# A change to a kernel

A Trainium2 kernel in Tile. Each change is traced through the code before it is run; then its result is given, and at the end why.

## The inputs

From the reference program:

~~~python
D_MODEL = 2048
BATCH = 1
SEQ = 1024
DEPTH = 1
GRID_W = 64
CTX_LEN = 256
N_MIXERS = 2
N_HEADS = 16
HEAD_DIM = D_MODEL // N_HEADS
NA_MAX_ROWS = 8
NA_COLS = 16
CONV_WIDTH = 3
N_EXPERTS = 16
EC_FACTOR = 2
D_FF_EXPERT = D_MODEL // 2
N_MOD = 6
RMS_EPS = 1e-6
NEG_INF = -1e30
N_CONV_LAYERS = (DEPTH + N_MIXERS - 1) // N_MIXERS
N_NA_LAYERS = DEPTH // N_MIXERS
kernel_name = "hybrid_shortconv_natten_ecmoe_dit"
_drawn_inputs = setup_inputs
def setup_inputs(seed: int = 0) -> dict:
    key = jax.random.key(seed)
    ks = jax.random.split(key, 20)
    D, F, E = D_MODEL, D_FF_EXPERT, N_EXPERTS
    nrm = jax.random.normal
    return {
        'x': nrm(ks[0], (BATCH, SEQ, D), jnp.float32),
        'c': nrm(ks[1], (BATCH, D), jnp.float32),
        'ctx': nrm(ks[2], (BATCH, CTX_LEN, D), jnp.float32),
        'c_ctx': nrm(ks[3], (D,), jnp.float32),
        'w_ada': nrm(ks[4], (DEPTH, D, N_MOD * D), jnp.float32) * (0.5 * D ** -0.5),
        'b_ada': nrm(ks[5], (DEPTH, N_MOD * D), jnp.float32) * 0.01,
        'norm_g': 1.0 + 0.02 * nrm(ks[6], (DEPTH, 2, D), jnp.float32),
        'conv_w_in': nrm(ks[7], (N_CONV_LAYERS, D, 3 * D), jnp.float32) * D ** -0.5,
        'conv_w': nrm(ks[8], (N_CONV_LAYERS, CONV_WIDTH, D), jnp.float32) * CONV_WIDTH ** -0.5,
        'conv_w_out': nrm(ks[9], (N_CONV_LAYERS, D, D), jnp.float32) * D ** -0.5,
        'attn_w_qkv': nrm(ks[10], (N_NA_LAYERS, D, 3 * D), jnp.float32) * D ** -0.5,
        'attn_w_out': nrm(ks[11], (N_NA_LAYERS, D, D), jnp.float32) * D ** -0.5,
        'attn_rpb': 0.1 * nrm(ks[12], (N_NA_LAYERS, N_HEADS, 2 * NA_MAX_ROWS - 1, 2 * NA_COLS - 1), jnp.float32),
        'w_router': nrm(ks[13], (DEPTH, D, E), jnp.float32) * D ** -0.5,
        'w1': nrm(ks[14], (DEPTH, E, D, F), jnp.float32) * D ** -0.5,
        'w3': nrm(ks[15], (DEPTH, E, D, F), jnp.float32) * D ** -0.5,
        'w2': nrm(ks[16], (DEPTH, E, F, D), jnp.float32) * F ** -0.5,
        'final_g': 1.0 + 0.02 * nrm(ks[17], (D,), jnp.float32),
    }
def setup_inputs(seed=0):
    import zlib
    import numpy as np
    out = dict(_drawn_inputs(seed))
    spreads = {}
    factors = {'b_ada': 3.645, 'norm_g': 3.933, 'final_g': 2.823}
    for name, (base, spread) in spreads.items():
        noise = np.random.default_rng([zlib.crc32(name.encode()), seed]).standard_normal(out[name].shape)
        drawn = base * np.exp(spread * noise) if base else spread * noise
        out[name] = __import__('jax').numpy.asarray(drawn.astype(out[name].dtype))
    for name, factor in factors.items():
        out[name] = (out[name] * factor).astype(out[name].dtype)
    return out
~~~

## The kernel

This version passes the check below. Parts that the changes do not touch are left out, as marked.

~~~python
from contextlib import ExitStack
import concourse.bass as bass
import concourse.tile as tile
from concourse import mybir
from concourse._compat import with_exitstack
F32 = mybir.dt.float32
F32R = mybir.dt.float32r
BF16 = mybir.dt.bfloat16
I32 = mybir.dt.int32
AF = mybir.ActivationFunctionType
OP = mybir.AluOpType
AX = mybir.AxisListType
P = 128
N = 1024
D = 2048
E = 16
F = 1024
CAP = 128
NC_ = N // P
KD = D // P
KF = F // P
EPS = 1e-6
NSLOT = 36
NPART = 10
def dram(t, offset, *dims):
    return bass.AP(tensor=t.tensor, offset=t.offset + offset, ap=[list(d) for d in dims])
@with_exitstack
def hybrid_layer(ctx: ExitStack, tc: tile.TileContext, x, c, w_ada, b_ada, norm_g, w_in, w_conv, w_out,
# ... lines 29 to 32 left out
    consts = ctx.enter_context(tc.tile_pool(name="consts", bufs=1))
    slots = ctx.enter_context(tc.tile_pool(name="slots", bufs=NSLOT))
    scratch = ctx.enter_context(tc.tile_pool(name="scratch", bufs=1, space=bass.MemoryType.DRAM))
    psum = ctx.enter_context(tc.tile_pool(name="psum", bufs=2, space=bass.MemoryType.PSUM))
    ctx.enter_context(tc.manual_schedule())
    def slot(dtype=F32, name="s"):
        return slots.tile([P, 1024], dtype, name=name, tag="s")
    def part(name):
        return slots.tile([P, 1024], F32R, name=name, tag="p", bufs=NPART)
    def acc_bank():
        return psum.tile([P, 512], F32, name="acc", tag="acc", bufs=6)
    def tr_bank():
        return psum.tile([P, 512], F32, name="tr", tag="tr", bufs=2)
    mm = nc.tensor.matmul
    def v3(t, b=128):
        return t.rearrange("p (a b) -> p a b", b=b)
    def split(raw, hi=None, lo=None):
        hi = part("hi") if hi is None else hi
        lo = part("lo") if lo is None else lo
        nc.scalar.copy(hi, raw)
        nc.vector.tensor_sub(lo, raw, hi.bitcast(F32))
        return hi, lo
    def rsqrt(y, v):
        nc.gpsimd.tensor_tensor(y, v, mhalf.to_broadcast([P, v.shape[1]]), op=OP.pow)
    ident = consts.tile([P, P], F32, name="ident")
    iot = consts.tile([P, P], F32, name="iot")
    nc.gpsimd.iota(iot, pattern=[[1, P]], base=0, channel_multiplier=-1, allow_small_or_imprecise_dtypes=True)
    nc.vector.tensor_scalar(ident, iot, 0.0, None, op0=OP.is_equal)
    before = consts.tile([P, P], BF16, name="before")
    nc.vector.tensor_scalar(before, iot, 0.0, None, op0=OP.is_gt)
    ones_b = consts.tile([P, P], BF16, name="ones_b")
    nc.vector.memset(ones_b, 1.0)
    ones = consts.tile([P, 1], F32, name="ones")
    nc.vector.memset(ones, 1.0)
    mhalf = consts.tile([P, 1], F32, name="mhalf")
    nc.vector.memset(mhalf, -0.5)
    slot_ids = iot
    nc.gpsimd.iota(slot_ids, pattern=[[1, P]], base=0, channel_multiplier=0, allow_small_or_imprecise_dtypes=True)
    work = ctx.enter_context(ExitStack())
    wp = work.enter_context(tc.tile_pool(name="work", bufs=2))
    rows = slot(name="rows")[:, :P]
    nc.scalar.dma_start(rows[0:16], dram(c, 0, [P, 16], [1, P]))
    nc.scalar.dma_start(rows[16:48], dram(norm_g, 0, [P, 32], [1, P]))
    nc.scalar.dma_start(rows[48:96], dram(w_conv, 0, [P, 48], [1, P]))
    nc.scalar.dma_start(rows[96:128], dram(b_ada, 0, [P, 32], [1, P]))
    wr = consts.tile([P, KD, E], F32, name="wr")
    nc.scalar.dma_start(wr, dram(w_router, 0, [E, P], [P * E, KD], [1, E]))
    ps = tr_bank()
    nc.tensor.transpose(ps[:, :P], rows, ident)
    cols = consts.tile([P, P], F32, name="cols")
    nc.vector.tensor_copy(cols, ps[:, :P])
    silu_c = consts.tile([P, KD], F32, name="silu_c")
    nc.scalar.activation(silu_c, cols[:, 0:16], AF.Silu)
    ng1, ng2 = cols[:, 16:32], cols[:, 32:48]
    ba1 = cols[:, 96:112]
    nc.vector.tensor_scalar(cols[:, 112:128], cols[:, 112:128], 1.0, None, op0=OP.add)
    ba2 = cols[:, 112:128]
    def wc(i, j):
        return cols[:, 48 + 16 * i + j:49 + 16 * i + j]
    rows2 = slot(name="rows2")[:16, :P]
    nc.scalar.dma_start(rows2, dram(final_g, 0, [P, 16], [1, P]))
    ps = tr_bank()
    nc.tensor.transpose(ps[:, :16], rows2, ident[:16, :16])
    fgc = consts.tile([P, KD], F32, name="fgc")
    nc.vector.tensor_copy(fgc, ps[:, :16])
    g2c = consts.tile([P, KD], F32, name="g2c")
    def spread(dst, col, b):
        ps = tr_bank()
        for i in range(4):
            nc.tensor.transpose(ps[:, i * P:(i + 1) * P], col[:, 4 * b + i:4 * b + i + 1].to_broadcast([P, P]), ident)
        nc.scalar.copy(dst, ps)
    G1 = consts.tile([P, KD], F32, name="G1")
    S1 = consts.tile([P, KD], F32, name="S1")
    G2 = consts.tile([P, KD], F32, name="G2")
    S2 = consts.tile([P, KD], F32, name="S2")
    ada1_acc, ada1_raw, ada1_n = {}, {}, [0]
    def load_ada1(upto):
        while ada1_n[0] < min(upto, 32):
            i = ada1_n[0]
            g, q = divmod(i, 4)
            ada1_raw[i] = []
            for m in range(2):
                t = slot(name="wa")
                nc.sync.dma_start(v3(t, 256), dram(w_ada, q * 4 * P * 6 * D + m * D + g * 256,
                                                   [6 * D, P], [P * 6 * D, 4], [1, 256]))
                ada1_raw[i].append(t)
            ada1_n[0] += 1
    def load_win(h):
        n, half = divmod(h, 2)
        j, part = divmod(n, 3)
        col = (2, 1, 0)[part] * D + j * P
        t = slot(name="wraw")
        nc.sync.dma_start(v3(t), dram(w_in, half * 8 * P * 3 * D + col, [3 * D, P], [P * 3 * D, 8], [1, P]))
        return t
    xcol = []
    for j in range(KD):
        t = slot(name="xcol")
        nc.sync.dma_start(v3(t), dram(x, j * P, [D, P], [P * D, NC_], [1, P]))
        xcol.append(t)
        if j % 2 and j < 12:
            load_ada1(j // 2 + 1)
    raws, whl = {}, {}
    hhi, hlo = [None] * KD, [None] * KD
    def win_split(h):
        whl[h] = split(raws.pop(h))
    def conv_in_mm(banks, h, k8, first, last):
        whi, wlo = whl[h]
        k = (h % 2) * 8 + k8
        ws, wl = whi[:, k8 * P:(k8 + 1) * P], wlo[:, k8 * P:(k8 + 1) * P]
        for i, (w, hh) in enumerate(((ws, hhi[k]), (ws, hlo[k]), (wl, hhi[k]))):
            for b in range(2):
                mm(banks[b], w, hh[:, b * 512:(b + 1) * 512], start=first and i == 0, stop=last and i == 2)
    banks = {}
    def conv_k(k):
        for n in range(3):
            conv_in_mm(banks[n], 2 * n + k // 8, k % 8, k == 0, k == KD - 1)
    def ada1_dve(i):
        g, q = divmod(i, 4)
        acc = ada1_acc[g]
        for kk in range(3 if q < 3 else 2):
            k = 4 * q + kk
            for m in range(2):
                w = v3(ada1_raw[i][m], 256)[:, kk]
                if k == 0:
                    nc.vector.tensor_scalar(acc[:, m], w, silu_c[:, k:k + 1], None, op0=OP.mult)
                else:
                    nc.vector.scalar_tensor_tensor(acc[:, m], w, silu_c[:, k:k + 1], acc[:, m],
                                                   op0=OP.mult, op1=OP.add)
    ada1_ps = {}
    def ada1_pe(i):
        g, q = divmod(i, 4)
        if q == 0:
            ada1_ps[g] = tr_bank()
        ps = ada1_ps[g]
        for kk in range(3 if q < 3 else 2, 4):
            k = 4 * q + kk
            for m in range(2):
                w = v3(ada1_raw[i][m], 256)[:, kk]
                for b in range(2):
                    mm(ps[:, 2 * m + b:2 * m + b + 1], w[:, b * P:(b + 1) * P], silu_c[:, k:k + 1],
                       start=q == 0 and m == 0 and b == 0, stop=False, skip_group_check=True)
    def hT(j):
        th = slot(name="hT")
        hi, lo = (part("hi"), part("lo")) if j < 2 else (slot(F32R, "hi"), slot(F32R, "lo"))
        nc.scalar.activation(hi, xT_t[j], AF.Identity, bias=S1[:, j:j + 1], scale=G1[:, j:j + 1])
        nc.scalar.activation(th, xT_t[j], AF.Identity, bias=S1[:, j:j + 1], scale=G1[:, j:j + 1])
        xT_t[j] = None
        hhi[j], hlo[j] = hi, lo
        return lambda: nc.vector.tensor_sub(lo, th, hi.bitcast(F32))
    ss = consts.tile([P, KD, NC_], F32, name="ss")
    xT_t = []
    def ada1_step(i):
        g, q = divmod(i, 4)
        if q == 0:
            ada1_acc[g] = wp.tile([P, 2, 256], F32, name="ada_acc")
        ada1_dve(i)
        ada1_pe(i)
        load_ada1(i + (7 if i < 12 else 4))
    def ada1_sum(g):
        acc, ps = ada1_acc.pop(g), ada1_ps[g]
        for m in range(2):
            for b in range(2):
                mm(ps[:, 2 * m + b:2 * m + b + 1], acc[:, m, b * P:(b + 1) * P], ones, start=False, stop=True,
                   skip_group_check=True)
    for j in range(KD):
        t = slot(name="xT")
        for b in range(2):
            ps = acc_bank()
            for i in range(4):
                nc.tensor.transpose(ps[:, i * P:(i + 1) * P], xcol[j][:, (4 * b + i) * P:(4 * b + i + 1) * P], ident)
            nc.scalar.copy(t[:, b * 512:(b + 1) * 512], ps)
        xT_t.append(t)
        sq = slot(name="sq")
        if j % 2:
            nc.scalar.activation(sq, xcol[j], AF.Square)
        else:
            nc.gpsimd.tensor_tensor(sq, xcol[j], xcol[j], op=OP.mult)
        nc.vector.tensor_reduce(ss[:, j], v3(sq), axis=AX.X, op=OP.add)
        xcol[j] = None
        if j % 2:
            ada1_step(j // 2)
            if j % 8 == 7:
                ada1_sum(j // 8)
    st = consts.tile([P, 3, NC_], F32, name="st")
    nc.vector.tensor_reduce(st[:, 0], ss.rearrange("p j c -> p c j"), axis=AX.X, op=OP.add)
    nc.vector.tensor_scalar(st[:, 1], st[:, 0], 1.0 / D, EPS, op0=OP.mult, op1=OP.add)
    rsqrt(st[:, 0], st[:, 1])
    rrow = slot(name="rrow")
    for b in range(2):
        ps = acc_bank()
        for i in range(4):
            nc.tensor.transpose(ps[:, i * P:(i + 1) * P],
                                st[:, 0, 4 * b + i:4 * b + i + 1].to_broadcast([P, P]), ident)
        nc.scalar.copy(rrow[:, b * 512:(b + 1) * 512], ps)
    for j in range(KD):
        if j < 2:
            nc.vector.tensor_mul(xT_t[j], xT_t[j], rrow)
        else:
            nc.gpsimd.tensor_tensor(xT_t[j], xT_t[j], rrow, op=OP.mult)
    banks = {n: [acc_bank(), acc_bank()] for n in range(3)}
    for n in range(3):
        raws[2 * n] = load_win(2 * n)
    lo_todo = []
    def ada1_finish(g):
        ps = ada1_ps.pop(g)
        d2 = slice(2 * g, 2 * g + 2)
        nc.vector.tensor_add(S1[:, d2], ps[:, 0:2], ba1[:, d2])
        nc.vector.tensor_add(G1[:, d2], ps[:, 2:4], ba2[:, d2])
        nc.vector.tensor_mul(G1[:, d2], G1[:, d2], ng1[:, d2])
        lo_todo.extend([hT(2 * g), hT(2 * g + 1)])
    ada1_finish(0)
    for n in range(3):
        win_split(2 * n)
    for g in range(2, 8):
        for q in range(4):
            ada1_step(4 * g + q)
            if q == 0:
                ada1_finish(g - 1)
            if q and lo_todo:
                lo_todo.pop(0)()
                if g == 2 and lo_todo and q > 1:
                    lo_todo.pop(0)()
            if q > 1:
                k = 2 * (g - 2) + q - 2
                conv_k(k)
                if k == 7:
                    for n in range(3):
                        whl.pop(2 * n)
                        raws[2 * n + 1] = load_win(2 * n + 1)
            if g == 6 and q == 0:
                for n in range(3):
                    win_split(2 * n + 1)
        ada1_sum(g)
    while lo_todo:
        lo_todo.pop(0)()
    ada1_finish(7)
    conv_k(12)
    conv_k(13)
    while lo_todo:
        lo_todo.pop(0)()
    for h in range(6, 9):
        raws[h] = load_win(h)
    for k in (14, 15):
        conv_k(k)
    mods = scratch.tile([1, D], F32, name="mods")
    ada_units = [(m, q) for m in (2, 3, 4, 5) for q in range(4)]
    ada_loads = [(u, kk) for u in range(len(ada_units)) for kk in range(8)]
    ada_raw, ada_acc = {}, {}
    def ada_load(i):
        if i >= len(ada_loads):
            return
        u, kk = ada_loads[i]
        m, q = ada_units[u]
        col = m * D + q * 512
        if kk == 0:
            a = wp.tile([P, 512], F32, name="ada_acc")
            nc.gpsimd.memset(a, 0.0)
            nc.gpsimd.dma_start(a[0:1], dram(b_ada, col, [512, 1], [1, 512]))
            ada_acc[u] = a
        t = slot(name="ada_raw").rearrange("p (a b) -> p a b", b=512)
        nc.sync.dma_start(t, dram(w_ada, kk * 2 * P * 6 * D + col, [6 * D, P], [P * 6 * D, 2], [1, 512]))
        ada_raw[i] = t
    def ada_use(i):
        if i < 0 or i >= len(ada_loads):
            return
        u, kk = ada_loads[i]
        m, q = ada_units[u]
        t, a = ada_raw.pop(i), ada_acc[u]
        for r in range(2):
            k = 2 * kk + r
            nc.vector.scalar_tensor_tensor(a, t[:, r], silu_c[:, k:k + 1], a, op0=OP.mult, op1=OP.add)
        if kk < 7:
            return
        ps = tr_bank()
        if m == 2:
            mm(ps[0:1], ones, a, start=True, stop=True)
            row = a[0:1]
            nc.scalar.copy(row, ps[0:1])
            nc.gpsimd.dma_start(mods[:, q * 512:(q + 1) * 512], row)
        else:
            for i in range(4):
                mm(ps[:, i:i + 1], a[:, i * P:(i + 1) * P], ones, start=True, stop=True)
            s = slice(4 * q, 4 * q + 4)
            if m in (3, 5):
                nc.vector.tensor_copy((S2 if m == 3 else g2c)[:, s], ps[:, :4])
            else:
                nc.vector.scalar_tensor_tensor(G2[:, s], ps[:, :4], 1.0, ng2[:, s], op0=OP.add, op1=OP.mult)
    zd = scratch.tile([KD, P, N], F32, name="zd")
    conv = {}
    def evac(n):
        j, part = divmod(n, 3)
        bk = banks.pop(n)
        if part == 0:
            u = slot(name="u")
            for b in range(2):
                nc.scalar.copy(u[:, b * 512:(b + 1) * 512], bk[b])
            conv[j] = u
        elif part == 1:
            u = conv[j]
            for b in range(2):
                s = slice(b * 512, (b + 1) * 512)
                nc.vector.tensor_mul(u[:, s], bk[b], u[:, s])
            t = slot(name="cv")
            nc.vector.tensor_scalar(t, u, wc(1, j), None, op0=OP.mult)
            nc.vector.scalar_tensor_tensor(t[:, 1:], u[:, :N - 1], wc(0, j), t[:, 1:], op0=OP.mult, op1=OP.add)
            nc.vector.scalar_tensor_tensor(t[:, :N - 1], u[:, 1:], wc(2, j), t[:, :N - 1], op0=OP.mult, op1=OP.add)
            conv[j] = t
        else:
            t = conv.pop(j)
            for b in range(2):
                s = slice(b * 512, (b + 1) * 512)
                nc.vector.tensor_mul(t[:, s], bk[b], t[:, s])
            nc.gpsimd.dma_start(zd[j], t)
    NH = 96
    LA = 4
    for n in range(3):
        whl.pop(2 * n + 1)
    for h in range(9, 6 + LA):
        raws[h] = load_win(h)
    for h in (6, 7):
        whl[h] = split(raws.pop(h), slot(F32R, "hi"), slot(F32R, "lo"))
    for n in range(3):
        evac(n)
    PARTS = ((0, 3), (3, 3), (6, 2))
    wo_seq = [(pt, q, kp) for pt in range(3) for q in range(4) for kp in range(8)]
    wraw, wo, zraw, zhl, xq_t = {}, {}, {}, {}, {}
    wo_n = [0, 0]
    def wo_load():
        i = wo_n[0]
        if i >= len(wo_seq):
            return
        pt, q, kp = wo_seq[i]
        t = slot(name="woraw")
        nc.sync.dma_start(v3(t, 512), dram(w_out, 2 * kp * P * D + q * 512, [D, P], [P * D, 2], [1, 512]))
        wraw[i] = t
        wo_n[0] += 1
    def wo_split():
        i = wo_n[1]
        if i >= len(wo_seq):
            return
        wo[wo_seq[i]] = split(wraw.pop(i))
        wo_n[1] += 1
    def zk(pt):
        return 1024 // (PARTS[pt][1] * P)
    def z_load(pt, i):
        c0, n = PARTS[pt]
        t = slot(name="zraw")[:, :zk(pt) * n * P]
        nc.sync.dma_start(v3(t, n * P), zd[i * zk(pt):(i + 1) * zk(pt), :, c0 * P:(c0 + n) * P]
                          .rearrange("k p t -> p k t"))
        zraw[pt, i] = t
    def z_split(pt, i):
        raw = zraw.pop((pt, i))
        w = zk(pt) * PARTS[pt][1] * P
        zhl[pt, i] = split(raw, slot(F32R, "hi")[:, :w], slot(F32R, "lo")[:, :w])
    def x_load(pt, q):
        c0, n = PARTS[pt]
        xq_t[pt, q] = []
        for i in range(0, n, 2):
            m = min(2, n - i)
            t = slot(name="xq")[:, :m * 512]
            nc.sync.dma_start(v3(t, 512), dram(x, (c0 + i) * P * D + q * 512, [D, P], [P * D, m], [1, 512]))
            xq_t[pt, q].append(t)
    pre = []
    for kp in range(7):
        pre.append((lambda kp=kp: z_load(0, kp)))
# ... lines 398 to 405 left out
    LAST = NH - 2
# ... lines 407 to 409 left out
    for h in range(6, NH):
        n, half = divmod(h, 2)
        if h + LA < NH:
            raws[h + LA] = load_win(h + LA)
        for _ in range(2):
            ada_load(na + 2)
            ada_use(na)
            na += 1
        if h + 2 < NH:
            win_split(h + 2)
        if half == 0:
            banks[n] = [acc_bank(), acc_bank()]
        for k8 in range(8):
            conv_in_mm(banks[n], h, k8, half == 0 and k8 == 0, half == 1 and k8 == 7)
            if h >= LAST:
                for _ in range(2):
                    if pre:
                        pre.pop(0)()
        whl.pop(h)
        if half:
            evac(n)
    while pre:
        pre.pop(0)()
    z_load(0, 7)
    work.close()
    mp = ctx.enter_context(tc.tile_pool(name="moe", bufs=2))
    p2 = ctx.enter_context(ExitStack())
    big = p2.enter_context(tc.tile_pool(name="big", bufs=2))
    wrp = consts.tile([P, KD, E], F32, name="wrp")
    nc.vector.tensor_tensor(wrp, wr, G2[:, :, None].to_broadcast([P, KD, E]), op=OP.mult)
    ps = tr_bank()
    for k in range(KD):
        mm(ps[:, :E], S2[:, k:k + 1].to_broadcast([P, P]), wr[:, k], start=k == 0, stop=k == KD - 1)
    rbias = consts.tile([P, E], F32, name="rbias")
    nc.vector.tensor_copy(rbias, ps[:, :E])
    g1b = [slot(name="g1b") for _ in range(2)]
    for i in range(2):
        nc.gpsimd.dma_start(g1b[i], mods[:, i * 1024:(i + 1) * 1024].to_broadcast([P, 1024]))
    x1d = [scratch.tile([N, 1024], F32, name=f"x1d{i}") for i in range(2)]
    accd = [scratch.tile([N, 1024], F32, name=f"accd{i}") for i in range(2)]
    def out_mm(bank, pt, i, q, k):
        kz, n = zk(pt), PARTS[pt][1]
        zh, zl = zhl[pt, k // kz]
        wh, wl = wo[pt, q, k // 2]
        zs = slice((k % kz) * n * P + i * P, (k % kz) * n * P + (i + 1) * P)
        ws = slice((k % 2) * 512, (k % 2 + 1) * 512)
        mm(bank, zh[:, zs], wh[:, ws], start=k == 0, stop=False)
        mm(bank, zh[:, zs], wl[:, ws], start=False, stop=False)
        mm(bank, zl[:, zs], wh[:, ws], start=False, stop=k == KD - 1)
    ss2 = consts.tile([P, NC_, 4], F32, name="ss2")
    r2 = consts.tile([P, NC_], F32, name="r2")
    aff = consts.tile([P, NC_, E], F32, name="aff")
    lg = consts.tile([P, 3, E], F32, name="lg")
    sm = consts.tile([P, 4, 4], F32, name="sm")
    lbank = {}
    def part_of(ch):
        pt = 0 if ch < 3 else 1 if ch < 6 else 2
        return pt, ch - PARTS[pt][0]
    def xblock(ch, q):
        pt, i = part_of(ch)
        return xq_t[pt, q][i // 2][:, (i % 2) * 512:(i % 2 + 1) * 512]
    def out_evac(bank, ch, q):
        t = big.tile([P, 512], F32, name="tmp")
        nc.vector.tensor_mul(t, bank, g1b[q // 2][:, (q % 2) * 512:(q % 2 + 1) * 512])
        xq = xblock(ch, q)
        nc.vector.tensor_add(xq, t, xq)
    def out_square(ch, q):
        t = big.tile([P, 512], F32, name="tmp")
        nc.scalar.activation(t, xblock(ch, q), AF.Square, accum_out=ss2[:, ch, q:q + 1])
    def x1_store(pt, q):
        c0, n = PARTS[pt]
        for dst in (x1d, accd):
            for i in range(0, n, 2):
                m = min(2, n - i)
                r0 = (c0 + i) * P
                nc.gpsimd.dma_start(dst[q // 2][r0:r0 + m * P, (q % 2) * 512:(q % 2 + 1) * 512]
                                    .rearrange("(c p) d -> p c d", p=P),
                                    v3(xq_t[pt, q][i // 2], 512))
    def out_transpose(ch, q):
        xq = xblock(ch, q)
        ps = tr_bank()
        for i in range(4):
            nc.tensor.transpose(ps[:, i * P:(i + 1) * P], xq[:, i * P:(i + 1) * P], ident)
        xT = big.tile([P, 512], F32, name="x1T")
        nc.scalar.copy(xT, ps)
        return xT
    def out_logits(ch, q, xT):
        pt, i0 = part_of(ch)
        if pt not in lbank:
            lbank[pt] = acc_bank()
        for i in range(4):
            k = 4 * q + i
            mm(lbank[pt][:, i0 * E:(i0 + 1) * E], xT[:, i * P:(i + 1) * P], wrp[:, k],
               start=i0 == 0 and k == 0, stop=k == KD - 1, skip_group_check=True)
    log_todo = []
    def router_step():
        if log_todo:
            out_logits(*log_todo.pop(0))
        if todo:
            t = todo.pop(0)
            log_todo.append((*t, out_transpose(*t)))
    warm = consts.tile([P, 1], F32, name="warm")
    def rms2(pt):
        c0, n = PARTS[pt]
        v = sm[:, 0, :n]
        nc.vector.tensor_reduce(v, ss2[:, c0:c0 + n], axis=AX.X, op=OP.add)
        nc.vector.tensor_scalar(v, v, 1.0 / D, EPS, op0=OP.mult, op1=OP.add)
        rsqrt(r2[:, c0:c0 + n], v)
        nc.scalar.activation(warm, ones, AF.Exp)
    def softmax(pt):
        c0, n = PARTS[pt]
        r = r2[:, c0:c0 + n, None].to_broadcast([P, n, E])
        l3 = lg[:, :n]
        a = aff[:, c0:c0 + n]
        m, d = sm[:, 2, :n], sm[:, 3, :n]
        nc.vector.tensor_mul(l3, lbank[pt][:, :n * E].rearrange("p (c e) -> p c e", e=E), r)
        nc.vector.tensor_add(l3, l3, rbias[:, None, :].to_broadcast([P, n, E]))
        nc.vector.tensor_reduce(m, l3, axis=AX.X, op=OP.max)
        nc.vector.tensor_sub(l3, l3, m[:, :, None].to_broadcast([P, n, E]))
        nc.scalar.activation(l3, l3, AF.Exp)
        nc.vector.tensor_reduce(d, l3, axis=AX.X, op=OP.add)
        nc.vector.reciprocal(d, d)
        nc.vector.tensor_mul(a, l3, d[:, :, None].to_broadcast([P, n, E]))
    best = {}
    def top_rounds(pt):
        c0, n = PARTS[pt]
        w = (n + (pt > 0)) * P
        def start():
            cand = mp.tile([E, 512], F32, name="cand", bufs=1)
            best[pt] = mp.tile([E, P], F32, name="best")
            if pt:
                nc.scalar.copy(cand[:, n * P:w], best[pt - 1])
            ps = tr_bank()
            for i in range(n):
                nc.tensor.transpose(ps[:E, i * P:(i + 1) * P], aff[:, c0 + i], ident)
            nc.scalar.copy(cand[:, :n * P], ps[:E, :n * P])
            best[pt, 0] = cand
        def one(r):
            m8, cand = best[pt][:, 8 * r:8 * r + 8], best[pt, 0][:, :w]
            nc.vector.max(m8, cand)
            if r < CAP // 8 - 1:
                nc.vector.match_replace(cand, m8, cand, -1.0)
        return [start] + [lambda r=r: one(r) for r in range(CAP // 8)]
    def wo_ready(key):
        while key not in wo:
            wo_load()
            wo_split()
    todo = []
    h2 = {}
    def out_part(pt, hooks):
        c0, n = PARTS[pt]
        kz = zk(pt)
        for q in range(4):
            if q < 3:
                x_load(pt, q + 1)
            elif pt < 2:
                x_load(pt + 1, 0)
            bk = [acc_bank() for _ in range(n)]
            nz = [0, 0]
            for k in range(KD):
                if k % 2 == 0:
                    if pt == 0 and q == 0 and k == 14:
                        z_split(0, 7)
                    wo_ready((pt, q, k // 2))
                    wo_load()
                    wo_split()
                if k % 2:
                    for i in range(n):
                        for kk in (k - 1, k):
                            out_mm(bk[i], pt, i, q, kk)
                if k % 3 == 2 or k == 15:
                    router_step()
                if k % 2 == 1:
                    wo.pop((pt, q, k // 2))
                if q == 3 and k % kz == kz - 1:
                    zhl.pop((pt, k // kz))
                    if pt < 2:
                        nn = KD // zk(pt + 1)
                        while nz[0] < nn and nz[0] * (KD // kz) <= (k // kz) * nn:
                            if nz[0] > nz[1]:
                                z_split(pt + 1, nz[1])
# ... lines 591 to 593 left out
                for f in hooks.get((q, k), ()):
                    f()
            if q == 3 and pt < 2:
                while nz[1] < KD // zk(pt + 1):
                    z_split(pt + 1, nz[1])
                    nz[1] += 1
            if pt == 2 and q == 3:
                out_evac(bk[0], c0, q)
                t0 = out_transpose(c0, q)
                out_square(c0, q)
                out_evac(bk[1], c0 + 1, q)
                out_square(c0 + 1, q)
                log_todo.extend([(c0, q, t0), (c0 + 1, q, out_transpose(c0 + 1, q))])
            else:
                for i in range(n):
                    out_evac(bk[i], c0 + i, q)
# ... lines 610 to 613 left out
    def up_chunks(e):
        for k in range(KD):
            for w in (w1, w3):
                chunks.append((w, e * D * F + k * P * F, F, k in (NAT if e else NAT0)))
    def down_chunks(e):
        for hf in range(2):
            for k in range(KF):
                chunks.append((w2, e * F * D + k * P * D + hf * 1024, D, False))
    NAT = (1, 3, 5, 7)
    NAT0 = (1, 3, 5, 7, 9, 11, 13, 15)
# ... lines 624 to 628 left out
    def is_nat(i):
        return chunks[i][3]
# ... lines 631 to 633 left out
    def c_load(pool=None):
        i = nload[0]
        if i >= len(chunks):
            return
        src, off, stride, _ = chunks[i]
        t = pool.tile([P, 1024], F32, name="craw", tag="e") if pool else slot(name="craw")
        nc.sync.dma_start(t, dram(src, off, [stride, P], [1, 1024]))
        craw[i] = t
        nload[0] += 1
    def c_split():
        i = nsplit[0]
        if i >= len(chunks):
            return
        if not is_nat(i):
            chl[i] = split(craw.pop(i))
        nsplit[0] += 1
    rows_e, rank_ps, rank_n = {}, {}, {}
    def rank_rows(e, c0, c1):
        if c0 == 0:
            rows_e[e] = slot(name="arow")
        for b in range(c0 // 4, (c1 + 3) // 4):
            lo, hi = max(c0, 4 * b), min(c1, 4 * b + 4)
            ps = tr_bank()
            for ch in range(lo, hi):
                nc.tensor.transpose(ps[:, (ch - 4 * b) * P:(ch - 4 * b + 1) * P],
                                    aff[:, ch, e:e + 1].to_broadcast([P, P]), ident)
            nc.scalar.copy(rows_e[e][:, lo * P:hi * P], ps[:, (lo - 4 * b) * P:(hi - 4 * b) * P])
    def rank_part(e, src, t0, t1):
        if e not in rank_ps:
            rank_ps[e] = acc_bank()
            rank_n[e] = 0
        ps, row = rank_ps[e], rows_e[e]
        a = aff[:, src, e:e + 1]
        g = slots.tile([P, 2048], BF16, name="cmp", tag="s")
        m = min(max(src + 1, t0), t1)
        if m > t0:
            nc.vector.tensor_scalar(g[:, t0 * P:m * P], row[:, t0 * P:m * P], a, None, op0=OP.is_lt)
        if t1 > m:
            nc.vector.tensor_scalar(g[:, m * P:t1 * P], row[:, m * P:t1 * P], a, None, op0=OP.is_le)
        own = t0 <= src < t1
        if own:
            nc.vector.scalar_tensor_tensor(g[:, N:N + P], row[:, src * P:(src + 1) * P], a, before,
                                           op0=OP.is_equal, op1=OP.mult)
        todo_mm = [(t, g[:, t * P:(t + 1) * P]) for t in range(t0, t1)]
        if own:
            todo_mm.append((src, g[:, N:N + P]))
        def count():
            for t, w in todo_mm:
                mm(ps[:, t:t + 1], w, ones_b[:, :1], start=rank_n[e] == 0, stop=True, skip_group_check=True)
                rank_n[e] += 1
        rank_todo.append(count)
    rank_todo = []
    def rank_flush():
        while rank_todo:
            rank_todo.pop(0)()
    K0, K1, K, SL = 5, 22, 24, 3
    K2, NR0 = 8, 3
    KG, KH = 12, 13
    def prefetch(n, limit):
        for _ in range(n):
            if nload[0] < limit:
                c_load()
# ... lines 696 to 703 left out
    for c_ in range(6):
# ... lines 705 to 712 left out
    aux = consts.tile([P, NC_, E, 6], F32R, name="aux")
    tok = consts.tile([P, NC_], F32, name="tok")
# ... lines 715 to 717 left out
    def aux_put(i, v):
        nc.gpsimd.tensor_copy(aux[:, :, :, i], v)
        nc.gpsimd.tensor_tensor(aux[:, :, :, i + 1], v, aux[:, :, :, i].bitcast(F32), op=OP.subtract)
# ... lines 721 to 729 left out
    thrb = consts.tile([P, E], F32, name="thrb")
    ge = consts.tile([P, 2, NC_, E], BF16, name="ge")
    need = consts.tile([P, E], F32, name="need")
    sel = consts.tile([P, NC_, E], F32, name="sel")
    pos_all = consts.tile([P, NC_, E], F32, name="pos_all")
    def place_1():
        ps = tr_bank()
        nc.tensor.transpose(ps[:, :E], best[2][:, CAP - 1:CAP].to_broadcast([E, P]), ident[:E, :E])
        nc.vector.tensor_copy(thrb, ps[:, :E])
        tb = thrb[:, None, :].to_broadcast([P, NC_, E])
        nc.vector.tensor_tensor(ge[:, 0], aff, tb, op=OP.is_gt)
        nc.vector.tensor_tensor(ge[:, 1], aff, tb, op=OP.is_equal)
# ... lines 742 to 761 left out
    def select(e):
# ... lines 763 to 768 left out
        ps = tr_bank()
# ... lines 770 to 774 left out
        inf = mp.tile([P, 4], F32, name="inf", bufs=4)
        idx = mp.tile([P, 1], I32, name="idx", bufs=4)
# ... lines 777 to 780 left out
    def half_rows(name):
        return slot(name=name)
    def gather(e):
        idx = info[e][1]
        xg[e] = [half_rows("xg") for _ in range(2)]
        for hf in range(2):
            nc.gpsimd.indirect_dma_start(out=xg[e][hf], out_offset=None, in_=x1d[hf][:, :],
                                         in_offset=bass.IndirectOffsetOnAxis(ap=idx[:, :1], axis=0))
    def gathered(e, hf):
        g = xg[e][hf]
        if e:
            nc.scalar.activation(g, g, AF.Copy, scale=info[e][0][:, 3:4])
        else:
            nc.vector.tensor_scalar(g, g, info[e][0][:, 3:4], None, op0=OP.mult)
    xe = {}
    def xe_part(e, b, quick=False):
        if b == 0:
            xe[e] = []
        if b % 2 == 0:
            xe[e].append([slot(name="xe"), slot(F32R, "hi"), slot(F32R, "lo")])
        t, hi, lo = xe[e][b // 2]
        g = xg[e][b // 2]
        ps = tr_bank()
# ... lines 804 to 825 left out
        split(t[:, s], hi[:, s], lo[:, s])
    def use_chunk(i, banks, sf, sh, sl, first, last):
        if is_nat(i):
            w = craw.pop(i)
            for b in range(2):
                mm(banks[b], sf, w[:, b * 512:(b + 1) * 512], start=first, stop=last)
            return
        wh, wl = chl.pop(i)
        for w, a, f, l in ((wh, sh, first, False), (wl, sh, False, False), (wh, sl, False, last)):
            for b in range(2):
                mm(banks[b], a, w[:, b * 512:(b + 1) * 512], start=f, stop=l)
    hmid, hT2 = {}, {}
    def gate_up(e, ab, ub):
        hm = slot(name="hm")
        for b in range(2):
            s = slice(b * 512, (b + 1) * 512)
            nc.scalar.activation(hm[:, s], ab[b], AF.Silu)
            nc.vector.tensor_mul(hm[:, s], ub[b], hm[:, s])
        hmid[e] = hm
    def hid_part(e, b):
        if b == 0:
            hT2[e] = (slot(F32R, "hh"), slot(F32R, "hl"))
        hh, hl = hT2[e]
        hm = hmid[e]
        ps = tr_bank()
        for i in range(4):
            nc.tensor.transpose(ps[:, i * P:(i + 1) * P], hm[:, (4 * b + i) * P:(4 * b + i + 1) * P], ident)
        s = slice(b * 512, (b + 1) * 512)
        nc.scalar.copy(hh[:, s], ps)
        nc.vector.tensor_sub(hl[:, s], ps, hh[:, s].bitcast(F32))
    step = [0]
    def kcap(i):
        return 30 if i < 32 else 28 if i < 64 else K
    def next_chunk():
        i = step[0]
        step[0] += 1
        while nsplit[0] <= min(i + SL, len(chunks) - 1):
            c_split()
        for _ in range(2):
            if nload[0] - i < kcap(i):
                c_load()
        return i
    def seg_up(e, hooks):
        ab = [acc_bank() for _ in range(2)]
        ub = [acc_bank() for _ in range(2)]
        for k in range(KD):
            t, xh, xl = xe[e][k // 8]
            s = slice((k % 8) * P, (k % 8 + 1) * P)
            for bk in (ab, ub):
                use_chunk(next_chunk(), bk, t[:, s], xh[:, s], xl[:, s], k == 0, k == KD - 1)
            for f in hooks.get(k, ()):
                f()
        xe.pop(e)
        gate_up(e, ab, ub)
    def seg_down(e, hooks, emit):
        hh, hl = hT2[e]
        for hf in range(2):
            yb = [acc_bank() for _ in range(2)]
            for k in range(KF):
                s = slice(k * P, (k + 1) * P)
                use_chunk(next_chunk(), yb, None, hh[:, s], hl[:, s], k == 0, k == KF - 1)
                for f in hooks.get(8 * hf + k, ()):
                    f()
            emit(hf, yb)
        hT2.pop(e)
    def y_evac(e, hf, yb):
        y = half_rows("y")
        for b in range(2):
            s = slice(b * 512, (b + 1) * 512)
            nc.vector.scalar_tensor_tensor(y[:, s], yb[b], info[e][0][:, 2:3], g2b[hf][:, s], op0=OP.mult, op1=OP.mult)
        return y
    def down_scatter(e, hooks):
        def emit(hf, yb):
            y = y_evac(e, hf, yb)
            nc.gpsimd.indirect_dma_start(out=accd[hf][:, :],
                                         out_offset=bass.IndirectOffsetOnAxis(ap=info[e][1][:, :1], axis=0),
                                         in_=y, in_offset=None, compute_op=OP.add)
        seg_down(e, hooks, emit)
    rank_rows(0, 6, 8)
    for c_ in (6, 7, 0, 1, 2, 3, 4, 5):
# ... lines 906 to 909 left out
    fin = ctx.enter_context(tc.tile_pool(name="fin", bufs=2))
    gather(0)
    rounds = top_rounds(2)
    for _ in range(SL):
        c_split()
    for _ in range(NR0):
        rounds.pop(0)()
    for _ in range(2):
# ... lines 918 to 920 left out
    def up_hooks(e):
        h = {k: [] for k in range(KD)}
        if e < E:
            h[8].append(lambda: select(e))
            h[KG].append(lambda: gather(e))
        h[KH].append(lambda: hid_part(e - 2, 0))
        h[KH + 1].append(lambda: hid_part(e - 2, 1))
        return h
# ... lines 929 to 942 left out
    g2b = [fin.tile([P, 1024], F32, name="g2b", tag="e") for _ in range(2)]
# ... lines 944 to 954 left out
    L = E - 1
# ... lines 956 to 959 left out
    def oht_part(b):
        ps = tr_bank()
        for i in range(4):
            nc.tensor.transpose(ps[:, i * P:(i + 1) * P], oh_t[L][:, (4 * b + i) * P:(4 * b + i + 1) * P].bitcast(F32), ident)
        nc.scalar.copy(oht[:, b * 512:(b + 1) * 512], ps)
# ... lines 965 to 971 left out
    def res_load(ch):
        for hf in range(2):
            res[ch, hf] = slot(name="fin")
            nc.sync.dma_start(res[ch, hf], accd[hf][ch * P:(ch + 1) * P, :])
    sf = consts.tile([P, NC_, 8], F32, name="sf")
    yhl, ylast = {}, []
    def last_mm(bk, ch, hf, first):
        yh, yl = yhl[hf]
        o = oht[:, ch * P:(ch + 1) * P]
        for b in range(2):
            s = slice(b * 512, (b + 1) * 512)
            mm(bk[b], o, yh[:, s], start=first, stop=False)
            mm(bk[b], o, yl[:, s], start=False, stop=True)
    def combine_0(ch):
        bk = [acc_bank() for _ in range(2)]
        last_mm(bk, ch, 0, True)
        t = res[ch, 0]
        for b in range(2):
            s = slice(b * 512, (b + 1) * 512)
            nc.vector.tensor_add(t[:, s], bk[b], t[:, s])
        sq = slot(name="sq")
        nc.scalar.activation(sq, t, AF.Square, accum_out=sf[:, ch, 0:1])
    def combine_1(ch):
        bk = [acc_bank() for _ in range(2)]
        for b in range(2):
            mm(bk[b], ident, res[ch, 1][:, b * 512:(b + 1) * 512], start=True, stop=False)
        last_mm(bk, ch, 1, False)
        sq = slot(name="sq")
        for b in range(2):
            nc.scalar.activation(sq[:, b * 512:(b + 1) * 512], bk[b], AF.Square, accum_out=sf[:, ch, 1 + b:2 + b])
        mid[ch] = bk
    def stats(ch):
        f = sf[:, ch]
        nc.vector.tensor_reduce(f[:, 3:4], f[:, 0:3], axis=AX.X, op=OP.add)
        nc.vector.tensor_scalar(f[:, 3:4], f[:, 3:4], 1.0 / D, EPS, op0=OP.mult, op1=OP.add)
        rsqrt(f[:, 4:5], f[:, 3:4])
    def finish_0(ch):
        r, bk = sf[:, ch, 4:5], mid.pop(ch)
        t0, t1 = res[ch, 0], res[ch, 1]
        nc.vector.scalar_tensor_tensor(t0, t0, r, fg[0], op0=OP.mult, op1=OP.mult)
        for b in range(2):
            s = slice(b * 512, (b + 1) * 512)
            nc.scalar.activation(t1[:, s], bk[b], AF.Copy, scale=r)
        store(ch, 0)
    def finish_1(ch):
        t1 = res[ch, 1]
        if ch < NC_ - 2:
            nc.gpsimd.tensor_tensor(t1, t1, fg[1], op=OP.mult)
        else:
            nc.vector.tensor_mul(t1, t1, fg[1])
        store(ch, 1)
    def store(ch, hf):
        nc.sync.dma_start(out[ch * P:(ch + 1) * P, hf * 1024:(hf + 1) * 1024], res[ch, hf])
    def last_emit(hf, yb):
        if hf == 0:
            ylast.append(y_evac(L, hf, yb))
            return
        y, yh, yl = slot(name="y"), part("hi"), part("lo")
        for b in range(2):
            s = slice(b * 512, (b + 1) * 512)
            nc.vector.scalar_tensor_tensor(y[:, s], yb[b], info[L][0][:, 2:3], g2b[hf][:, s], op0=OP.mult, op1=OP.mult)
            split(y[:, s], yh[:, s], yl[:, s])
        yhl[hf] = yh, yl
    def split_first():
        yhl[0] = split(ylast.pop())
# ... lines 1037 to 1053 left out
_INS = ["x", "c", "w_ada", "b_ada", "norm_g", "conv_w_in", "conv_w", "conv_w_out", "w_router", "w1", "w3", "w2",
        "final_g"]
def kernel(**inputs):
# ... lines 1057 to 1061 left out
    for name in _INS:
        a = np.ascontiguousarray(inputs[name])
        arrays[name] = a
        args.append(nc.dram_tensor(name, a.shape, mybir.dt.from_np(a.dtype), kind="ExternalInput").ap())
    o = nc.dram_tensor("out", (1, N, D), F32, kind="ExternalOutput").ap()
# ... lines 1067 to 1071 left out
~~~

## The check

Each version is built for the chip and then run in the instruction-level simulator with its race detector on. The run must end, and the outputs must be finite and agree with the reference within bounds. A version can fail by a data race, a semaphore race, a deadlock, NaN or inf, wrong values, a read of memory that it has not written, or a refusal by the build. The simulator fills memory that was never written with NaN and refuses most reads of bytes that still belong to an earlier tile. Tile gives a tile its slot at its first write; tiles of one tag take their slots in the order in which the code first writes them, while other ready work may be reordered; a deadlock over slots is found when the kernel is built.

## Change 1, to the kernel above

~~~diff
--- before.py
+++ after.py
@@ -105,17 +105,16 @@
     S1 = consts.tile([P, KD], F32, name="S1")
     G2 = consts.tile([P, KD], F32, name="G2")
     S2 = consts.tile([P, KD], F32, name="S2")
-    ada1_acc, ada1_raw, ada1_n = {}, {}, [0]
+    ada1_acc, ada1_ps, ada1_raw, ada1_n = {}, {}, {}, [0]
     def load_ada1(upto):
-        while ada1_n[0] < min(upto, 32):
+        while ada1_n[0] < min(upto, 64):
             i = ada1_n[0]
-            g, q = divmod(i, 4)
-            ada1_raw[i] = []
-            for m in range(2):
-                t = slot(name="wa")
-                nc.sync.dma_start(v3(t, 256), dram(w_ada, q * 4 * P * 6 * D + m * D + g * 256,
-                                                   [6 * D, P], [P * 6 * D, 4], [1, 256]))
-                ada1_raw[i].append(t)
+            g, r = divmod(i, 8)
+            t = slot(name="wa")
+            for a in range(2):
+                nc.sync.dma_start(t[:, a * 512:(a + 1) * 512].rearrange("p (m b) -> p m b", m=2),
+                                  dram(w_ada, (2 * r + a) * P * 6 * D + g * 256, [6 * D, P], [D, 2], [1, 256]))
+            ada1_raw[i] = t
             ada1_n[0] += 1
     def load_win(h):
         n, half = divmod(h, 2)
@@ -124,13 +123,13 @@
         t = slot(name="wraw")
         nc.sync.dma_start(v3(t), dram(w_in, half * 8 * P * 3 * D + col, [3 * D, P], [P * 3 * D, 8], [1, P]))
         return t
-    xcol = []
-    for j in range(KD):
-        t = slot(name="xcol")
-        nc.sync.dma_start(v3(t), dram(x, j * P, [D, P], [P * D, NC_], [1, P]))
-        xcol.append(t)
-        if j % 2 and j < 12:
-            load_ada1(j // 2 + 1)
+    xrow = []
+    for c_ in range(NC_):
+        xrow.append([slots.tile([P, 1024], F32, name="xrow", tag="p", bufs=NPART) if c_ < 5 else slot(name="xrow")
+                     for _ in range(2)])
+        for hf in range(2):
+            nc.sync.dma_start(xrow[c_][hf], x[c_ * P:(c_ + 1) * P, hf * 1024:(hf + 1) * 1024])
+    load_ada1(8)
     raws, whl = {}, {}
     hhi, hlo = [None] * KD, [None] * KD
     def win_split(h):
@@ -143,137 +142,108 @@
             for b in range(2):
                 mm(banks[b], w, hh[:, b * 512:(b + 1) * 512], start=first and i == 0, stop=last and i == 2)
     banks = {}
-    def conv_k(k):
-        for n in range(3):
-            conv_in_mm(banks[n], 2 * n + k // 8, k % 8, k == 0, k == KD - 1)
-    def ada1_dve(i):
-        g, q = divmod(i, 4)
-        acc = ada1_acc[g]
-        for kk in range(3 if q < 3 else 2):
-            k = 4 * q + kk
-            for m in range(2):
-                w = v3(ada1_raw[i][m], 256)[:, kk]
-                if k == 0:
-                    nc.vector.tensor_scalar(acc[:, m], w, silu_c[:, k:k + 1], None, op0=OP.mult)
-                else:
-                    nc.vector.scalar_tensor_tensor(acc[:, m], w, silu_c[:, k:k + 1], acc[:, m],
-                                                   op0=OP.mult, op1=OP.add)
-    ada1_ps = {}
-    def ada1_pe(i):
-        g, q = divmod(i, 4)
-        if q == 0:
+    def conv_k(k, n):
+        if n not in banks:
+            banks[n] = [acc_bank(), acc_bank()]
+        conv_in_mm(banks[n], 2 * n + k // 8, k % 8, k == 0, k == KD - 1)
+        if k % 8 == 7:
+            whl.pop(2 * n + k // 8)
+    def ada1_step(i):
+        g, r = divmod(i, 8)
+        if r == 0:
+            ada1_acc[g] = wp.tile([P, 512], F32, name="ada_acc")
             ada1_ps[g] = tr_bank()
-        ps = ada1_ps[g]
-        for kk in range(3 if q < 3 else 2, 4):
-            k = 4 * q + kk
-            for m in range(2):
-                w = v3(ada1_raw[i][m], 256)[:, kk]
-                for b in range(2):
-                    mm(ps[:, 2 * m + b:2 * m + b + 1], w[:, b * P:(b + 1) * P], silu_c[:, k:k + 1],
-                       start=q == 0 and m == 0 and b == 0, stop=False, skip_group_check=True)
-    def hT(j):
-        th = slot(name="hT")
-        hi, lo = (part("hi"), part("lo")) if j < 2 else (slot(F32R, "hi"), slot(F32R, "lo"))
-        nc.scalar.activation(hi, xT_t[j], AF.Identity, bias=S1[:, j:j + 1], scale=G1[:, j:j + 1])
-        nc.scalar.activation(th, xT_t[j], AF.Identity, bias=S1[:, j:j + 1], scale=G1[:, j:j + 1])
-        xT_t[j] = None
-        hhi[j], hlo[j] = hi, lo
-        return lambda: nc.vector.tensor_sub(lo, th, hi.bitcast(F32))
-    ss = consts.tile([P, KD, NC_], F32, name="ss")
-    xT_t = []
-    def ada1_step(i):
-        g, q = divmod(i, 4)
-        if q == 0:
-            ada1_acc[g] = wp.tile([P, 2, 256], F32, name="ada_acc")
-        ada1_dve(i)
-        ada1_pe(i)
-        load_ada1(i + (7 if i < 12 else 4))
+        acc, ps = ada1_acc[g], ada1_ps[g]
+        t = ada1_raw.pop(i).rearrange("p (a m) -> p a m", a=2)
+        on_pe = r in ADA_PE
+        for a in range(2 - on_pe):
+            k = 2 * r + a
+            if k == 0:
+                nc.vector.tensor_scalar(acc, t[:, a], silu_c[:, k:k + 1], None, op0=OP.mult)
+            else:
+                nc.vector.scalar_tensor_tensor(acc, t[:, a], silu_c[:, k:k + 1], acc, op0=OP.mult, op1=OP.add)
+        if on_pe:
+            k = 2 * r + 1
+            for b in range(4):
+                mm(ps[:, b:b + 1], t[:, 1, b * P:(b + 1) * P], silu_c[:, k:k + 1],
+                   start=r == ADA_PE[0] and b == 0, stop=False, skip_group_check=True)
+        load_ada1(i + 1 + LA1)
+    ADA_PE = (1, 3, 5, 7)
+    LA1 = 9
     def ada1_sum(g):
         acc, ps = ada1_acc.pop(g), ada1_ps[g]
-        for m in range(2):
-            for b in range(2):
-                mm(ps[:, 2 * m + b:2 * m + b + 1], acc[:, m, b * P:(b + 1) * P], ones, start=False, stop=True,
-                   skip_group_check=True)
-    for j in range(KD):
-        t = slot(name="xT")
-        for b in range(2):
-            ps = acc_bank()
-            for i in range(4):
-                nc.tensor.transpose(ps[:, i * P:(i + 1) * P], xcol[j][:, (4 * b + i) * P:(4 * b + i + 1) * P], ident)
-            nc.scalar.copy(t[:, b * 512:(b + 1) * 512], ps)
-        xT_t.append(t)
-        sq = slot(name="sq")
-        if j % 2:
-            nc.scalar.activation(sq, xcol[j], AF.Square)
-        else:
-            nc.gpsimd.tensor_tensor(sq, xcol[j], xcol[j], op=OP.mult)
-        nc.vector.tensor_reduce(ss[:, j], v3(sq), axis=AX.X, op=OP.add)
-        xcol[j] = None
-        if j % 2:
-            ada1_step(j // 2)
-            if j % 8 == 7:
-                ada1_sum(j // 8)
-    st = consts.tile([P, 3, NC_], F32, name="st")
-    nc.vector.tensor_reduce(st[:, 0], ss.rearrange("p j c -> p c j"), axis=AX.X, op=OP.add)
-    nc.vector.tensor_scalar(st[:, 1], st[:, 0], 1.0 / D, EPS, op0=OP.mult, op1=OP.add)
-    rsqrt(st[:, 0], st[:, 1])
-    rrow = slot(name="rrow")
-    for b in range(2):
-        ps = acc_bank()
-        for i in range(4):
-            nc.tensor.transpose(ps[:, i * P:(i + 1) * P],
-                                st[:, 0, 4 * b + i:4 * b + i + 1].to_broadcast([P, P]), ident)
-        nc.scalar.copy(rrow[:, b * 512:(b + 1) * 512], ps)
-    for j in range(KD):
-        if j < 2:
-            nc.vector.tensor_mul(xT_t[j], xT_t[j], rrow)
-        else:
-            nc.gpsimd.tensor_tensor(xT_t[j], xT_t[j], rrow, op=OP.mult)
-    banks = {n: [acc_bank(), acc_bank()] for n in range(3)}
-    for n in range(3):
-        raws[2 * n] = load_win(2 * n)
-    lo_todo = []
+        for b in range(4):
+            mm(ps[:, b:b + 1], acc[:, b * P:(b + 1) * P], ones, start=False, stop=True, skip_group_check=True)
     def ada1_finish(g):
         ps = ada1_ps.pop(g)
         d2 = slice(2 * g, 2 * g + 2)
         nc.vector.tensor_add(S1[:, d2], ps[:, 0:2], ba1[:, d2])
         nc.vector.tensor_add(G1[:, d2], ps[:, 2:4], ba2[:, d2])
         nc.vector.tensor_mul(G1[:, d2], G1[:, d2], ng1[:, d2])
-        lo_todo.extend([hT(2 * g), hT(2 * g + 1)])
-    ada1_finish(0)
-    for n in range(3):
-        win_split(2 * n)
-    for g in range(2, 8):
-        for q in range(4):
-            ada1_step(4 * g + q)
-            if q == 0:
+    hT_todo = {}
+    def hT(j):
+        th = slot(name="hT")
+        hi, lo = (part("hi"), part("lo")) if j < 2 else (slot(F32R, "hi"), slot(F32R, "lo"))
+        nc.scalar.activation(hi, xT[j], AF.Identity, bias=S1[:, j:j + 1], scale=G1[:, j:j + 1])
+        nc.scalar.activation(th, xT[j], AF.Identity, bias=S1[:, j:j + 1], scale=G1[:, j:j + 1])
+        hhi[j], hlo[j] = hi, lo
+        hT_todo[j] = lambda: nc.vector.tensor_sub(lo, th, hi.bitcast(F32))
+    ss = consts.tile([P, NC_, 4], F32, name="ss")
+    xT = [slot(name="xT") for _ in range(KD)]
+    for c_ in range(NC_ + 1):
+        if c_ < NC_:
+            for hf in range(2):
+                sq = slot(name="sq")
+                nc.scalar.activation(sq, xrow[c_][hf], AF.Square, accum_out=ss[:, c_, hf:hf + 1])
+            v, r1 = ss[:, c_, 2:3], ss[:, c_, 3:4]
+            nc.vector.tensor_add(v, ss[:, c_, 0:1], ss[:, c_, 1:2])
+            nc.vector.tensor_scalar(v, v, 1.0 / D, EPS, op0=OP.mult, op1=OP.add)
+            rsqrt(r1, v)
+            for hf in range(2):
+                nc.vector.tensor_scalar(xrow[c_][hf], xrow[c_][hf], r1, None, op0=OP.mult)
+        if c_:
+            s = slice((c_ - 1) * P, c_ * P)
+            for q in range(4):
+                ps = acc_bank()
+                for i in range(4):
+                    k = (4 * q + i) % 8
+                    nc.tensor.transpose(ps[:, i * P:(i + 1) * P], xrow[c_ - 1][q // 2][:, k * P:(k + 1) * P], ident)
+                for i in range(4):
+                    if q < 2:
+                        nc.scalar.copy(xT[4 * q + i][:, s], ps[:, i * P:(i + 1) * P])
+                    else:
+                        nc.vector.tensor_copy(xT[4 * q + i][:, s], ps[:, i * P:(i + 1) * P])
+            xrow[c_ - 1] = None
+    def win_load3(half):
+        for n in range(3):
+            raws[2 * n + half] = load_win(2 * n + half)
+    win_load3(0)
+    for g in range(10):
+        for r in range(8):
+            if g < 8:
+                ada1_step(8 * g + r)
+            if r == 1 and 0 < g < 9:
+                ada1_sum(g - 1)
                 ada1_finish(g - 1)
-            if q and lo_todo:
-                lo_todo.pop(0)()
-                if g == 2 and lo_todo and q > 1:
-                    lo_todo.pop(0)()
-            if q > 1:
-                k = 2 * (g - 2) + q - 2
-                conv_k(k)
+                for j in (2 * g - 2, 2 * g - 1):
+                    hT(j)
+            if r in (3, 5) and 0 < g < 9:
+                j = 2 * g - 2 + r // 5
+                hT_todo.pop(j)()
+            if g == 1 and 2 <= r < 5:
+                win_split(2 * r - 4)
+            if g == 4 and r == 7:
+                win_load3(1)
+            if 2 <= g and 1 <= r < 4:
+                k = 2 * (g - 2) + 1
+                conv_k(k, r - 1)
                 if k == 7:
-                    for n in range(3):
-                        whl.pop(2 * n)
-                        raws[2 * n + 1] = load_win(2 * n + 1)
-            if g == 6 and q == 0:
-                for n in range(3):
-                    win_split(2 * n + 1)
-        ada1_sum(g)
-    while lo_todo:
-        lo_todo.pop(0)()
-    ada1_finish(7)
-    conv_k(12)
-    conv_k(13)
-    while lo_todo:
-        lo_todo.pop(0)()
-    for h in range(6, 9):
-        raws[h] = load_win(h)
-    for k in (14, 15):
-        conv_k(k)
+                    win_split(2 * r - 1)
+            if 0 < g < 9 and 5 <= r:
+                conv_k(2 * (g - 1), r - 5)
+        if g == 8:
+            for h in range(6, 9):
+                raws[h] = load_win(h)
     mods = scratch.tile([1, D], F32, name="mods")
     ada_units = [(m, q) for m in (2, 3, 4, 5) for q in range(4)]
     ada_loads = [(u, kk) for u in range(len(ada_units)) for kk in range(8)]
@@ -345,8 +315,6 @@
             nc.gpsimd.dma_start(zd[j], t)
     NH = 96
     LA = 4
-    for n in range(3):
-        whl.pop(2 * n + 1)
     for h in range(9, 6 + LA):
         raws[h] = load_win(h)
     for h in (6, 7):
~~~

### Trace

1. Hunks in order.
 - `load_ada1`: one tag-"s" tile per unit, two DMAs each, 64 units instead of 32 pairs; dict `ada1_ps` moves up.
 - `xcol` becomes `xrow`: 16 tiles of [P,1024], the first 10 in tag "p", 6 in tag "s"; `load_ada1(8)`.
 - `conv_k(k, n)`: makes acc banks lazily and pops `whl`.
 - `ada1_step`, `ada1_sum`, `ada1_finish`: a [P,512] accumulator, four PSUM columns of a tr bank.
 - `hT`: reads `xT[j]`, puts the subtraction in `hT_todo`.
 - `ss` becomes [P,NC_,4]; sums of squares, scaling and transposes run per row chunk; `st` and `rrow` go.
 - New g, r loop with `win_load3`; the later `whl.pop(2 * n + 1)` loop goes.

2. Weight unit. `i = 8g + r`. The destination `t[:, a * 512:(a + 1) * 512]` split by m=2 is [P,2,256]. The source, row `(2 * r + a) * P`, columns `m*D + g*256`, has dims [P],[2],[256]. Shapes match. r=7, a=1 gives k=15, the last block; g=7 ends at column 2048 of its m. In bounds. The view `(a m)` with a=2 gives `t[:, a]` as [P,512] for k=2r+a, with columns m*256+b.

3. Does every k enter exactly once? `ADA_PE = (1, 3, 5, 7)`. At r=0 the vector engine takes k=0 (plain multiply, initialises acc) and k=1. At r=1 it takes k=2, the tensor engine k=3. At r=7: 14 and 15. All 16 are covered. `ADA_PE` and `LA1` are defined before the first call.

4. PSUM bits of that bank. `start=r == ADA_PE[0] and b == 0` is set at r=1, b=0 only. The Trainium skill's PSUM page states that this clears the bits of the whole bank over the written quadrants; the output has 128 partitions, so columns 1 to 3 overwrite on their first write and later ones add. `ada1_sum` adds the reduction of acc over partitions through `ones`. Columns 0,1 are m=0 and 2,3 are m=1, exactly what `ada1_finish` reads into S1 and G1. Each vector instruction there has at most one PSUM input. Closed.

5. tr banks, two of them. Bank g is first written at r=1 of g, just before `ada1_sum(g - 1)` in the same trip; bank g-2 was last read by `ada1_finish` at r=1 of g-1. At most two are live. The `ada_acc` tiles, bufs=2, follow the same pattern. Nothing else in these loops takes a tr bank: row transposes use `acc_bank()`.

6. Row statistics. Square with `accum_out=ss[:, c_, hf:hf + 1]` fills columns 0 and 1; `v` is column 2, `r1` column 3, written by `rsqrt`. Shapes are [P,1], and `v.shape[1]` is 1. The operands are in SBUF, so GPSIMD may use them. The in-place scale of `xrow` comes after the squares, and Tile orders these accesses. No column is read before it is written.

7. Transposes. At c_=1..8 chunk c_-1 is transposed: q=0,1 from half 0, q=2,3 from half 1, `k = (4 * q + i) % 8`, giving block 4q+i, into `xT[4 * q + i][:, s]`. Eight chunks of 128 fill all 1024 columns of 16 tiles. Each bank is read by one engine only. Four acc banks per trip out of six, each freed by its copies before anything later depends on it.

8. Is the matrix result the same? Previously x was transposed and multiplied by a broadcast row of r; now x*r is transposed. Token scale then G1 and S1 in `hT`: same value.

9. Tag "p", 10 buffers. `xrow` takes 10, all last read in the transposes at c_=5 or earlier. Later parts: hi and lo of j=0,1 (4, kept for all later `conv_in_mm`) and three pairs of `whl` (6): 10. At g=5, `conv_k(7, n)` precedes `win_split(2 * r - 1)`: r=1 splits 1, after the last reader of pair 0. k=6 ran at g=4, r=5..7. So two parts are free for each split. Closed.

10. Tag "s", 36 slots, in program order. Before the g loop: 6 `xrow`, 8 `wa`, 16 `xT`: 30, plus two or so `sq`; `rows` and `rows2` have ended. The last trip frees the six. Then 3 `wraw`: 27. Each step uses unit i before it loads up to i+10, leaving at most 9 after the load.
 - g=1, r=1: 9 + 16 + 3 = 28; hi and lo are parts, two `th` at most: 30.
 - g=5, r=1: `xT` 8, hi/lo 12, wa 9, `wraw` 3 = 32. hi8 and th8 make 34, xT[8] ends: 33; hi9 and th9 make 35, then 34; the splits free three.
 - g=6, r=1: 6 + 16 + 9 = 31, then 33, 32, 34, 33. lo10 at r=3 makes 34, then th10 ends.
 - g=7, r=1: 4 + 20 + 6 = 30.
 - g=8: 28 after the lo tiles; three `wraw` make 31.
 No allocation waits on a later instruction. After it the unchanged tail starts from the same set: 28 hi/lo and h=6..8.

11. Does each conv product read written operands? Even k=2(g-1) at r=5..7: `hT(2g-2)` at r=1, its lo at r=3. g=1: k=0 at r=5, `win_split(0),(2),(4)` at r=2,3,4. Odd k=2(g-2)+1 at g, r=1..3: lo of it was written at r=5 of g-1. Middle, k=8 at g=5, r=5: splits 1,3,5 at r=1..3, loaded at g=4, r=7. Last: k=14 at g=8, k=15 at g=9, r=1..3. In total k=0..15 once for each n, start at k=0 and stop at 15.

12. Pops. `whl.pop` at k=7 removes 2n, at k=15 2n+1, so the deleted later loop is not needed. `hT_todo.pop(j)`: r=3 gives 2g-2, r=5 gives 2g-1, through g=8. `banks` 0..2 take six acc banks, after all the row transposes, and are present for `evac`. `ada1_sum(7)` runs at g=8.

13. Shape of x. `x[c_ * P:(c_ + 1) * P, hf * 1024:...]` needs a two-dimensional x; earlier reads used `dram` with flat offsets. The input array is (1,1024,2048), and the lines that adapt arguments (29-32, 1057-1061, 1067-1071) are left out. `out` is declared (1,N,D) yet stored as `out[ch * P:..., ...]`, so some unseen line drops its leading dimension; whether x is treated likewise is not shown. This remains open.

14. Weighing. The slot, bank and product counts close. The riskiest new access is `xrow` in the "p" buffers that `hT` and `win_split` take over, closed by the transposes that end before the g loop. The only residue is the two-dimensional index of x, which would show as a build refusal or an access out of bounds. The forecast is a pass.

Verdict before the run: it passes the check (chance of passing: 84 in 100).

### Result

The version passed the check.

## Why change 1 passed

A near version deadlocked:

~~~text
DeadlockException: Deadlock detected!
Tile sq_228 (needed by I-229, InstActivation from kernel.py::195) is waiting for a slot of tag 's' of pool 'slots' (bufs=36); all of that tag's slots are held by wa_141, wa_143, wa_145, wa_147, wa_149, wa_151, wa_153, wa_155, xT_158, xT_159, xT_160, xT_161, xT_162, xT_163, xT_164, xT_165, xT_166, xT_167, xT_168, xT_169, xT_170, xT_171, xT_172, xT_173, xrow_117, xrow_118, xrow_121, xrow_122, xrow_125, xrow_126, xrow_129, xrow_130, xrow_133, xrow_134, xrow_137, xrow_138.
If the tiles on a line above must be live at the same time, raise bufs= for their tag or give some of them another tag.
  line 1033, in kernel: with tile.TileContext(nc) as tc:
~~~

From that version to this one:

~~~diff
--- before.py
+++ after.py
@@ -112,6 +112,7 @@
             g, r = divmod(i, 8)
             t = slot(name="wa")
-            nc.sync.dma_start(t.rearrange("p (a m b) -> p a m b", a=2, m=2),
-                              dram(w_ada, 2 * r * P * 6 * D + g * 256, [6 * D, P], [P * 6 * D, 2], [D, 2], [1, 256]))
+            for a in range(2):
+                nc.sync.dma_start(t[:, a * 512:(a + 1) * 512].rearrange("p (m b) -> p m b", m=2),
+                                  dram(w_ada, (2 * r + a) * P * 6 * D + g * 256, [6 * D, P], [D, 2], [1, 256]))
             ada1_raw[i] = t
             ada1_n[0] += 1
@@ -125,5 +126,6 @@
     xrow = []
     for c_ in range(NC_):
-        xrow.append([slot(name="xrow") for _ in range(2)])
+        xrow.append([slots.tile([P, 1024], F32, name="xrow", tag="p", bufs=NPART) if c_ < 5 else slot(name="xrow")
+                     for _ in range(2)])
         for hf in range(2):
             nc.sync.dma_start(xrow[c_][hf], x[c_ * P:(c_ + 1) * P, hf * 1024:(hf + 1) * 1024])
~~~

The place most easily broken is tag "s", which has `NSLOT = 36` slots. Before the g loop, three sets of its tiles are live together. The 8 `wa` units from `load_ada1(8)` are first released by `ada1_step`, written after the row loop. The 16 `xT` tiles are first written at c_=1 and released only by `hT`, also in the g loop. The `xrow` tiles leave chunk by chunk, but a chunk must first pass its Square, which needs a `sq` slot.

The line that keeps this right is `tag="p", bufs=NPART) if c_ < 5 else slot(name="xrow")`. It puts 10 of the 16 rows into the 10 "p" buffers, idle until the g loop, so "s" holds 8 + 16 + 6 = 30 and leaves 6 slots for `sq`.

The near version put all 16 rows in "s": 8 + 16 + 16 = 40. Its message lists 8 `wa`, 16 `xT` and 12 `xrow`, exactly 36, while `sq_228` waits. Four rows, likely chunks 0 and 1, had already gone. The next Square had no slot, so no further row could be scaled, transposed and released.

The rule that a blocked slot is found at build comes from the check's text and the message. The near version produced no program.

On a chip. No chip run of this version is shown, and a pass in the simulator leaves that open.

The trace in hindsight. The forecast was right. Step 10 decided it, with 6 + 8 + 16 = 30 slots before the g loop; step 9 closed the borrowed "p" buffers, 4 + 6 = 10. One phrase in step 10 is false: "The last trip frees the six". Chunks 5, 6 and 7 are transposed at c_=6, 7 and 8, so each of those trips frees two; the count of 27 afterwards stands. Step 13 rested on left-out lines about the shape of `x`; the pass settles that `x[c_ * P:(c_ + 1) * P, ...]` builds and reads correctly. Step 14 named the "p" reuse as the riskiest access, though the near version shows the tighter point was the "s" count.

To carry over. When a change keeps input rows and their transposed copies live in one slot tag, add up every tile whose release is written later, plus the scratch tile that each release needs, against `bufs`.
